# A change to a kernel

A Trainium2 kernel in Tile for eight cores. Each change is traced through the code before it is run; then its result is given, and at the end why.

## The inputs

From the reference program:

~~~python
D_MODEL = 2048
BATCH = 1
SEQ = 256
DEPTH = 1
MIX_WIDTH = D_MODEL
POOL_WIDTH = D_MODEL // 2
POOL_WINDOWS = (2, 4, 8, 16)
N_POOL_GROUPS = len(POOL_WINDOWS)
POOL_GROUP_DIM = POOL_WIDTH // N_POOL_GROUPS
HGRN_WIDTH = MIX_WIDTH - POOL_WIDTH
HGRN_EXPAND = 128
HGRN_HEADS = HGRN_WIDTH // HGRN_EXPAND
HGRN_HEAD_I = HGRN_WIDTH // HGRN_HEADS
HGRN_QK = HGRN_HEADS * HGRN_EXPAND
IN_WIDTH = POOL_WIDTH + 2 * HGRN_QK + 2 * HGRN_WIDTH
CHUNK = 64
D_FF = 5632
N_MOD = 9
EPS = 1e-6
kernel_name = "hybrid_pool_hgrn2_macaron_adaln"
_drawn_inputs = setup_float32
def setup_float32(seed: int = 0) -> dict:
    key = jax.random.key(0)
    ks = jax.random.split(key, 20)
    L, D = DEPTH, D_MODEL
    nrm = jax.random.normal
    return {
        "x": nrm(ks[0], (BATCH, SEQ, D), jnp.float32),
        "c": nrm(ks[1], (BATCH, D), jnp.float32),
        "w_ada": nrm(ks[2], (L, D, N_MOD * D), jnp.float32) * (0.5 * D ** -0.5),
        "b_ada": nrm(ks[3], (L, N_MOD * D), jnp.float32) * 0.01,
        "norm1_w": 1.0 + 0.02 * nrm(ks[4], (L, D), jnp.float32),
        "ffn1_gate": nrm(ks[5], (L, D, D_FF), jnp.float32) * D ** -0.5,
        "ffn1_up": nrm(ks[6], (L, D, D_FF), jnp.float32) * D ** -0.5,
        "ffn1_down": nrm(ks[7], (L, D_FF, D), jnp.float32) * D_FF ** -0.5,
        "norm2_w": 1.0 + 0.02 * nrm(ks[8], (L, D), jnp.float32),
        "w_in": nrm(ks[9], (L, D, IN_WIDTH), jnp.float32) * D ** -0.5,
        "pool_w": nrm(ks[10], (L, N_POOL_GROUPS, POOL_GROUP_DIM, POOL_GROUP_DIM), jnp.float32) * POOL_GROUP_DIM ** -0.5,
        "pool_scale": 1.0 + 0.1 * nrm(ks[11], (L, POOL_WIDTH), jnp.float32),
        "lb_logits": 0.1 * nrm(ks[12], (L + 1, HGRN_QK), jnp.float32),
        "gnorm_w": 1.0 + 0.02 * nrm(ks[13], (L, HGRN_HEAD_I), jnp.float32),
        "w_out": nrm(ks[14], (L, MIX_WIDTH, D), jnp.float32) * MIX_WIDTH ** -0.5,
        "norm3_w": 1.0 + 0.02 * nrm(ks[15], (L, D), jnp.float32),
        "ffn2_gate": nrm(ks[16], (L, D, D_FF), jnp.float32) * D ** -0.5,
        "ffn2_up": nrm(ks[17], (L, D, D_FF), jnp.float32) * D ** -0.5,
        "ffn2_down": nrm(ks[18], (L, D_FF, D), jnp.float32) * D_FF ** -0.5,
        "final_norm_w": 1.0 + 0.02 * nrm(ks[19], (D,), jnp.float32),
    }
def setup_float32(seed=0):
    import zlib
    import numpy as np
    out = dict(_drawn_inputs(seed))
    spreads = {}
    factors = {'b_ada': 5.355,
     'norm1_w': 8.0,
     'norm2_w': 8.0,
     'pool_scale': 9.099,
     'lb_logits': 8.0,
     'gnorm_w': 27.175,
     'norm3_w': 31.44,
     'final_norm_w': 25.599}
    for name, (base, spread) in spreads.items():
        noise = np.random.default_rng([zlib.crc32(name.encode()), seed]).standard_normal(out[name].shape)
        drawn = base * np.exp(spread * noise) if base else spread * noise
        out[name] = __import__('jax').numpy.asarray(drawn.astype(out[name].dtype))
    for name, factor in factors.items():
        out[name] = (out[name] * factor).astype(out[name].dtype)
    return out
def setup_inputs():
    return {k: jnp.asarray(v).astype(jnp.bfloat16) for k, v in setup_float32(0).items()}
~~~

## The kernel

This version passes the check below. Parts that the changes do not touch are left out, as marked.

~~~python
from contextlib import ExitStack
import numpy as np
import ml_dtypes
import concourse.bass as bass
import concourse.tile as tile
from concourse import mybir
BF = mybir.dt.bfloat16
F32 = mybir.dt.float32
AF = mybir.ActivationFunctionType
OP = mybir.AluOpType
AX = mybir.AxisListType
G = [list(range(8))]
D = 2048
EPS = 1e-6
WINDOWS = (2, 4, 8, 16)
LO_LEVELS = (16, 8, 4, 2, 1)
MESH = ("core_a", "core_b", "hbm")
def input_shard_spec():
    return {
        "ffn1_gate": (None, None, MESH),
        "ffn1_up": (None, None, MESH),
        "ffn1_down": (None, MESH, None),
        "ffn2_gate": (None, None, MESH),
        "ffn2_up": (None, None, MESH),
        "ffn2_down": (None, MESH, None),
    }
def _pool_table():
    t = np.arange(256)
    out = np.zeros((4, 256, 256), np.float32)
    for g, w in enumerate(WINDOWS):
        s = t[:, None]
        m = (s <= t[None, :]) & (s > t[None, :] - w)
        out[g] = m / np.minimum(t + 1, w)[None, :]
        out[g] -= np.eye(256)
    return out.astype(ml_dtypes.bfloat16)
def _mask_table():
    p = np.arange(128) % 32
    t = np.arange(32)
    m = np.zeros((128, 6, 32), np.float32)
    for l, b in enumerate(LO_LEVELS):
        same = (p[:, None] // (2 * b)) == (t[None, :] // (2 * b))
        m[:, l] = same & ((p[:, None] % (2 * b)) < b) & ((t[None, :] % (2 * b)) >= b)
    m[:, 5] = p[:, None] == t[None, :]
    return m.astype(ml_dtypes.bfloat16), (np.arange(128)[:, None] // 32 == np.arange(128)[None, :] // 32).astype(ml_dtypes.bfloat16)
def _decay_table():
    cols = []
    for B in LO_LEVELS + (64, 32):
        for t in range(128):
            m = t // (2 * B) * 2 * B + B - 1
            v = np.zeros(128, np.float32)
            if t > m:
                v[m + 1:t + 1] = 1
            else:
                v[t + 1:m + 1] = 1
            cols.append(v)
    for t in range(128):
        v = np.zeros(128, np.float32)
        v[t + 1:] = 1
        cols.append(v)
    for t in range(128):
        v = np.zeros(128, np.float32)
        v[:t + 1] = 1
        cols.append(v)
    return np.stack(cols, 1).astype(np.uint8)
def kernel(tc, ins, outs):
    nc = tc.nc
# ... lines 67 to 74 left out
    def load(out, in_, cost, after=None):
        d = nc.sync.dma_start(out=out, in_=in_)
        if after is not None:
            tc.add_manual_dep(
                d.ins, after.ins.name,
                mybir.DependencyInfo(mybir.DependencyClass.Sync, mybir.DependencyReason.DATA),
                reason="an exchange goes first")
        total = cost
        for prev, pc in reversed(issued):
            if total >= limit[0]:
                tc.add_manual_dep(
                    d.ins, prev.ins.name,
                    mybir.DependencyInfo(mybir.DependencyClass.Sync, mybir.DependencyReason.DATA),
                    reason="bulk loads stay few in flight")
                break
            total += pc
        issued.append((d, cost))
        return d
    with tc.sbuf_pool(name="one", bufs=1) as one, tc.sbuf_pool(name="rot", bufs=2) as rot, \
            tc.sbuf_pool(name="ada", bufs=3) as adap, \
            tc.psum_pool(name="gu", bufs=6) as pgu, tc.psum_pool(name="mm", bufs=2) as pmm, \
            tc.manual_schedule():
        def S(shape, dt, name):
            return one.tile(shape, dt, name=name)
        gu1 = gu2 = S([128, 16, 1408], BF, "wgu")
        wi = S([128, 5, 16, 128], BF, "wi")
        stage = ExitStack()
        cur = [stage.enter_context(tc.sbuf_pool(name="first", bufs=1))]
        def L(shape, dt, name):
            return cur[0].tile(shape, dt, name=name)
        def next_stage(name):
            stage.close()
            cur[0] = stage.enter_context(tc.sbuf_pool(name=name, bufs=1, reuse_waits="tile"))
        ident = S([128, 128], BF, "ident")
        smc = L([16, 128], BF, "smc")
        sma = L([20, 128], BF, "sma")
        smb = L([11, 128], BF, "smb")
        x_in = ins["x"][0]
        xt = L([128, 2, D], BF, "xt")
        table = nc.scalar.preload_act_table_set
        table("natural_log_exp_and_others")
        for T in range(2):
            load(xt[:, T, :], x_in[128 * T:128 * T + 128, :], 1.6)
        nc.scalar.dma_start(out=smc[:], in_=ins["c"][0].rearrange("(a b) -> a b", b=128))
        nc.scalar.dma_start(out=ident[:], in_=t_ident[:, :])
        pid = nc.partition_id()
        idle = S([128, 512], BF, "idle")
        nc.vector.memset(idle[:], 0.0)
        own = lambda ap: ap[bass.ds(pid * 256, 256)].rearrange("(a b) -> a b", b=128)
        bada = ins["b_ada"][0].rearrange("(j f) -> j f", j=9)
        for c in range(2):
            nc.gpsimd.dma_start(out=sma[9 * c:9 * c + 9, :], in_=bada[:, bass.ds(pid * 256 + 128 * c, 128)])
        nc.gpsimd.dma_start(out=sma[18:20, :], in_=own(ins["norm1_w"][0]))
        mask = S([128, 6, 32], BF, "mask")
        bmask = S([128, 128], BF, "bmask")
        ptab = S([128, 2, 256], BF, "ptab")
        decay = S([128, 1152], BF, "decay")
        decay8 = L([128, 1152], mybir.dt.uint8, "decay8")
        xo = L([128, 2, 256], BF, "xo")
        def late_smalls():
            sy = nc.scalar.dma_start
            sy(out=xo[:], in_=x_in[:, bass.ds(pid * 256, 256)].rearrange("(a p) d -> p a d", p=128))
            sy(out=smb[0:2, :], in_=own(ins["norm2_w"][0]))
            sy(out=smb[2:4, :], in_=own(ins["norm3_w"][0]))
            sy(out=smb[4:6, :], in_=own(ins["final_norm_w"]))
            sy(out=smb[6:7, :], in_=ins["gnorm_w"][:, :])
            sy(out=smb[7:9, :], in_=ins["lb_logits"][:, bass.ds(pid * 128, 128)])
            sy(out=smb[9:11, :], in_=ins["pool_scale"][0, bass.ds((pid // 2) * 256, 256)].rearrange("(a b) -> a b", b=128))
        def late_tables():
            sy = nc.gpsimd.dma_start
            sy(out=mask[:], in_=t_mask[:, :, :])
            sy(out=bmask[:], in_=t_bmask[:, :])
            sy(out=ptab[:], in_=t_pool[bass.ds(pid // 2, 1), :, :].rearrange("o (a p) t -> p (o a) t", p=128))
            sy(out=decay8[:], in_=t_decay[:, :])
            nc.gpsimd.tensor_copy(out=decay[:], in_=decay8[:])
        def keep_clock(n):
            ps = pmm.tile([128, 512], F32, name="mm")
            for _ in range(n):
                nc.tensor.matmul(ps[:], lhsT=idle[:, 0:128], rhs=idle[:], start=True, stop=True)
        ones = S([128, 128], BF, "ones")
        nc.vector.memset(ones[:], 1.0)
# ... lines 156 to 165 left out
        rb = [S([128, 8, 256], BF, f"rb{T}") for T in range(2)]
        ub = [S([128, 8, 260], BF, f"ub{T}") for T in range(2)]
        ub2 = [S([128, 8, 260], BF, f"ub2{T}") for T in range(2)]
        um = [S([128, 260], BF, f"um{T}") for T in range(2)]
        for T in range(2):
            nc.vector.memset(um[T][:], 0.0)
        mrecv = S([128, 8, 4], F32, "mrecv")
        ssrecv = [S([128, 8, 1], F32, f"ssrecv{i}") for i in range(4)]
        mod = S([128, 9, 2], F32, "mod")
        cols = S([128, 47], F32, "cols")
        cact = S([128, 16], BF, "cact")
        w_ada = ins["w_ada"][0]
        def ada_load(j, w=None, h0=0, h1=4, after=None):
            w = w or adap.tile([128, 16, 256], BF, name="wada")
            src = w_ada[:, bass.ds(pid * 256 + j * D, 256)].rearrange("(k p) f -> p k f", p=128)
            for h in range(h0, h1):
                load(w[:, 4 * h:4 * h + 4, :], src[:, 4 * h:4 * h + 4, :], 0.8, after)
                after = None
            return w
        def ada_mm(j, w, out=None):
            ps = pmm.tile([128, 512], F32, name="mm")
            for k in range(16):
                for c in range(2):
                    nc.tensor.matmul(ps[:, c:c + 1], lhsT=w[:, k, 128 * c:128 * c + 128], rhs=cact[:, k:k + 1],
                                     start=k + c == 0, stop=k + c == 16, skip_group_check=True)
            nc.vector.tensor_add(out=mod[:, j, :] if out is None else out, in0=ps[:, 0:2],
                                 in1=cols[:, 16:34].rearrange("p (c j) -> p c j", c=2)[:, :, j])
        wa = [ada_load(1), ada_load(0)]
        def rstd(out, ms, scale):
            nc.scalar.activation(out=out, in_=ms, func=AF.Ln, scale=scale, bias=epsc[:])
            return nc.scalar.activation(out=out, in_=out, func=AF.Exp, scale=-0.5)
        ss0 = L([128, 2], F32, "ss0")
        xnT = L([128, 16, 256], BF, "xnT")
        def x_stats(T):
            nc.scalar.activation(out=send[T][:].rearrange("p r t -> p (r t)"), in_=xt[:, T, :], func=AF.Square, accum_out=ss0[:, T:T + 1])
            rstd(ss0[:, T:T + 1], ss0[:, T:T + 1], 1.0 / D)
        def x_scale(T):
            nc.vector.tensor_scalar_mul(out=xt[:, T, :], in0=xt[:, T, :], scalar1=ss0[:, T:T + 1])
        def x_transpose(T, q):
            ps = pgu.tile([128, 8, 128], BF, name="gu")
            for k in range(8):
                kt = 8 * q + k
                nc.tensor.transpose(ps[:, k, :], xt[:, T, 128 * kt:128 * kt + 128], ident[:])
            nc.vector.tensor_copy(out=xnT[:, 8 * q:8 * q + 8, 128 * T:128 * T + 128], in_=ps[:])
        keep_clock(7)
        x_stats(0)
        x_stats(1)
        pst = pmm.tile([128, 1024], BF, name="mm")
        nc.tensor.transpose(pst[:, 0:16], smc[:], ident[0:16, 0:16])
        nc.vector.tensor_copy(out=cols[:, 0:16], in_=pst[:, 0:16])
        x_scale(0)
        pst = pmm.tile([128, 1024], BF, name="mm")
        nc.tensor.transpose(pst[:, 0:20], sma[:], ident[0:20, 0:20])
        nc.vector.tensor_copy(out=cols[:, 16:36], in_=pst[:, 0:20])
        identf = S([128, 128], F32, "identf")
        nc.vector.tensor_copy(out=identf[:], in_=ident[:])
        x_transpose(0, 0)
        ce = L([128, 16], F32, "ce")
        nc.scalar.activation(out=ce[:], in_=cols[:, 0:16], func=AF.Exp, scale=-1.0)
        nc.scalar.activation(out=ce[:], in_=ce[:], func=AF.Ln, bias=1.0)
        nc.scalar.activation(out=ce[:], in_=ce[:], func=AF.Exp, scale=-1.0)
        x_scale(1)
        x_transpose(0, 1)
        nc.vector.tensor_mul(out=cact[:], in0=ce[:], in1=cols[:, 0:16])
        x_transpose(1, 0)
        x_transpose(1, 1)
        def load_gu(w, gname, uname, p0=0, p1=16, after=None):
            for piece in range(p0, p1):
                e, gi = piece // 2, piece % 2
                ks = slice(2 * e, 2 * e + 2)
                src = ins[(gname, uname)[gi]][0].rearrange("(k p) f -> p k f", p=128)
                load(w[:, ks, 704 * gi:704 * gi + 704], src[:, ks, :], 1.1, after)
                after = None
        def load_down(nm):
            src = ins[nm][0]
            for k in (4, 3, 2, 1, 0):
                load(wd[:, k, :], src[64 + 128 * k:192 + 128 * k, :], 1.6)
            load(wd[64:128, 5, :], src[0:64, :], 0.8)
        def coll(n, shared):
            return tc.collective(replica_groups=G, shared_outs=[s[:] for s in shared], sems=n)
        def gather(cc, i, out, in_, pat="R p f -> S p R f"):
            inc = cc.remote_dma_broadcast_einops(out, in_, remote_sem=cc.sems[i], repeat=pat)
            cc.wait_inc(cc.sems[i], inc, acquire=[out])
        def a2a(cc, i, T):
            inc = cc.remote_dma_broadcast_einops(rb[T][:], send[T][:], remote_sem=cc.sems[i], rearrange="R p S f -> S p R f")
            cc.wait_inc(cc.sems[i], inc, acquire=[rb[T][:]])
        wo = S([128, 3, D], BF, "wo")
        pw = S([128, 256], BF, "pw")
        def tok(T):
            return slice(128 * T, 128 * T + 128)
        def act_in(buf, T, kt, n=128):
            o = 130 * (kt % 2)
            return buf[T][:, kt // 2, o:o + n]
        def reduce_half(T, gate):
            t1 = rot.tile([128, 4, 256], BF, name="t1")
            nc.vector.tensor_add(out=t1[:], in0=rb[T][:, 0:4, :], in1=rb[T][:, 4:8, :])
            yield
            t2 = rot.tile([128, 2, 256], BF, name="t2")
            nc.vector.tensor_add(out=t2[:], in0=t1[:, 0:2, :], in1=t1[:, 2:4, :])
            yield
            t3 = rot.tile([128, 2, 128], F32, name="t3")
            nc.vector.tensor_add(out=t3[:].rearrange("p c t -> p (c t)"), in0=t2[:, 0, :], in1=t2[:, 1, :])
            yield
            add_residual(t3[:], tok(T), gate)
        def add_residual(total, ts, gate):
            for c in range(2):
                nc.vector.scalar_tensor_tensor(out=xT[:, c, ts], in0=total[:, c, :], scalar=gate[:, c:c + 1],
                                               in1=xT[:, c, ts], op0=OP.mult, op1=OP.add)
        def pe_reduce(parts, n, big=False):
            ps = pgu.tile([128, 512], F32, name="gu") if big else pmm.tile([128, 512], F32, name="mm")
            for r in range(8):
                nc.tensor.matmul(ps[:, 0:2 * n], lhsT=ident[:], rhs=parts[:, r, :], start=r == 0, stop=r == 7)
            return ps[:, 0:2 * n].rearrange("p (c t) -> p c t", c=2)
        xa = S([128, 2, 128], F32, "xa")
        ga = S([128, 2], F32, "ga")
        def prepare_input(T, gate, amul):
            nc.vector.tensor_mul(out=ga[:], in0=gate, in1=amul)
            for c in range(2):
                nc.vector.tensor_scalar_mul(out=xa[:, c, :], in0=xT[:, c, tok(T)], scalar1=amul[:, c:c + 1])
        def next_input(cc, i, T, total, gate, buf):
            for c in range(2):
                last = nc.vector.scalar_tensor_tensor(out=um[T][:, 130 * c:130 * c + 128], in0=total[:, c, :], scalar=ga[:, c:c + 1],
                                                      in1=xa[:, c, :], op0=OP.mult, op1=OP.add)
            gather(cc, i, buf[T][:], um[T][:])
            add_residual(total, tok(T), gate)
            return last
        def squares(T):
            sq = rot.tile([128, 2, 128], BF, name="sq")
            nc.scalar.activation(out=sq[:], in_=xT[:, :, tok(T)], func=AF.Square)
            return sq
        def sumsq(sq):
            pss = pmm.tile([128, 512], F32, name="mm")
            for c in range(2):
                nc.tensor.matmul(pss[:, 0:1], lhsT=sq[:, c, :], rhs=ones[:, 0:1], start=c == 0, stop=c == 1)
            return pss
        def next_ss(cc, i, sq, recv):
            pss = sumsq(sq)
            so = rot.tile([128, 1], F32, name="so")
            nc.scalar.copy(out=so[:], in_=pss[:, 0:1])
            gather(cc, i, recv[:], so[:])
        def tok_rstd(src, out):
            nc.vector.tensor_reduce(out=out, in_=src, axis=AX.X, op=OP.add)
            return rstd(out, out, 1.0 / D)
        def bcast_rows(rc, name):
            ps = pmm.tile([128, 512], F32, name="mm")
            dg = rot.tile([128, 128], F32, name="dg")
            nc.vector.tensor_scalar_mul(out=dg[:], in0=identf[:], scalar1=rc)
            nc.tensor.matmul(ps[:, 0:128], lhsT=onesf[:], rhs=dg[:], start=True, stop=True)
            o = S([128, 128], F32, name)
            nc.scalar.copy(out=o[:], in_=ps[:, 0:128])
            return o
        def run(gen, n=99):
            for _ in range(n):
                if next(gen, gen) is gen:
                    return
# ... lines 321 to 324 left out
        def down(T, engs):
            early = []
            def part(q, ps, ks):
                for r in range(2):
                    for c in range(2):
                        kt = 2 * (2 * q + r) + c
                        for k in ks:
                            nc.tensor.matmul(ps[:, r, c, :], lhsT=wd[:, k, 128 * kt:128 * kt + 128], rhs=act[:, k, tok(T)],
                                             start=k == 4 and r + c == 0, stop=k == 5 and r + c == 2, skip_group_check=True)
            if T == 0:
                for q in range(2):
                    early.append(pgu.tile([128, 2, 2, 128], F32, name="gu"))
                    part(q, early[q], (4, 3, 2, 1))
            for q in range(4):
                if q < len(early):
                    ps = early[q]
                    part(q, ps, (0, 5))
                else:
                    ps = pgu.tile([128, 2, 2, 128], F32, name="gu")
                    part(q, ps, (4, 3, 2, 1, 0, 5))
                eng = nc.vector.tensor_copy if engs[q] == "v" else nc.scalar.copy
                evacs.append(eng(out=send[T][:, 2 * q:2 * q + 2, :], in_=ps[:].rearrange("p r c t -> p r (c t)")))
                yield
        shift_cols = [m[:].rearrange("p (c t) -> p c t", c=2)[:, :, 128] for m in um]
        with coll(7, [mrecv] + rb + ub + ssrecv[0:2]) as cc:
            msend = S([128, 4], F32, "msend")
            ada_mm(1, wa[0])
            nc.vector.scalar_tensor_tensor(out=msend[:, 0:2], in0=mod[:, 1, :], scalar=1.0, in1=cols[:, 34:36],
                                           op0=OP.add, op1=OP.mult)
            ada_mm(0, wa[1], msend[:, 2:4])
# ... lines 355 to 367 left out
            def silu(**kw):
                nc.scalar.activation(func=AF.Silu, **kw)
            def evac1(i, ps):
                if i == 5:
                    silu(out=sg1[64:128, 4, :], in_=ps[0:64, 0, :])
                    held.append(ps)
                    return
                lo = i - 1 if i else 5
                silu(out=sg1[0:64, i, :], in_=ps[64:128, 0, :])
                silu(out=sg1[64:128, lo, :], in_=ps[0:64, 0, :])
                nc.vector.tensor_mul(out=act[:, i, :], in0=ps[:, 1, :], in1=sg1[:, i, :])
                if i == 0:
                    nc.vector.tensor_mul(out=act[64:128, 5, :], in0=held[0][64:128, 0, :], in1=sg1[64:128, 5, :])
            tiles = {i: pgu.tile([128, 2, 256], F32, name="gu") for i in (4, 3, 2, 1, 5, 0)}
            def mm1(i, kt, st, sp):
                if i < 5:
                    for h in range(2):
                        nc.tensor.matmul(tiles[i][:, h, :], lhsT=gu1[:, kt, 768 * h + 128 * i:768 * h + 128 * i + 128],
                                         rhs=xnT[:, kt, :], start=st and h == 0, stop=sp and h == 1, skip_group_check=True)
                else:
                    nc.tensor.matmul(tiles[i][:, 0, :], lhsT=gu1[:, kt, 640:768], rhs=xnT[:, kt, :],
                                     start=st, stop=sp, skip_group_check=True)
            for kt in range(10):
                for i in range(6):
                    mm1(i, kt, kt == 0, False)
            for n, i in enumerate((5, 4, 3, 2, 1, 0)):
                for kt in range(10, 16):
                    mm1(i, kt, False, kt == 15)
                evac1(i, tiles[i])
                if n == 2:
                    pst2 = pmm.tile([128, 1024], BF, name="mm")
                    nc.tensor.transpose(pst2[:, 0:11], smb[:], ident[0:11, 0:11])
                    nc.vector.tensor_copy(out=cols[:, 36:47], in_=pst2[:, 0:11])
                    pso = pmm.tile([128, 2, 256], BF, name="mm")
                    for c in range(2):
                        for T in range(2):
                            nc.tensor.transpose(pso[:, c, 128 * T:128 * T + 128], xo[:, T, 128 * c:128 * c + 128], ident[:])
                    nc.vector.tensor_copy(out=xT[:], in_=pso[:])
            table("natural_log_exp_and_others")
            wa = [ada_load(2), ada_load(4), ada_load(3)]
            w_in = ins["w_in"][0]
            def load_mixer(p0, p1, after=None):
                for piece in range(p0, p1):
                    slot, h = piece // 4, piece % 4
                    j = (2, 1, 4, 3, 0)[slot]
                    src = w_in[:, bass.ds(pid * 128 + j * 1024, 128)].rearrange("(k p) f -> p k f", p=128)
                    load(wi[:, slot, 4 * h:4 * h + 4, :], src[:, 4 * h:4 * h + 4, :], 0.8, after)
                    after = None
            load_mixer(0, 10)
            run(down(0, "vsvs"))
            a2a(cc, 1, 0)
            dw = S([128, 2, 128], BF, "dw")
            for c in range(2):
                nc.vector.tensor_scalar_mul(out=dw[:, c, :], in0=ident[:], scalar1=cols[:, 40 + c:41 + c])
            lbt = S([128, 2], F32, "lbt")
            nc.vector.tensor_sub(out=lbt[:, 0:1], in0=cols[:, 43:44], in1=cols[:, 44:45])
            nc.scalar.activation(out=lbt[:, 0:1], in_=lbt[:, 0:1], func=AF.Exp)
            nc.vector.tensor_scalar_add(out=lbt[:, 0:1], in0=lbt[:, 0:1], scalar1=1.0)
            nc.vector.reciprocal(out=lbt[:, 0:1], in_=lbt[:, 0:1])
            nc.vector.tensor_scalar_max(out=lbt[:, 0:1], in0=lbt[:, 0:1], scalar1=1e-18)
            nc.vector.tensor_scalar(out=lbt[:, 1:2], in0=lbt[:, 0:1], scalar1=-1.0, scalar2=1.0, op0=OP.mult, op1=OP.add)
# ... lines 429 to 432 left out
            ada_mm(4, wa[1])
            nc.vector.scalar_tensor_tensor(out=amul[:, 1, :], in0=mod[:, 4, :], scalar=1.0, in1=cols[:, 36:38],
                                           op0=OP.add, op1=OP.mult)
            ada_mm(3, wa[2])
            nc.vector.tensor_copy(out=shift_cols[0], in_=mod[:, 3, :])
            run(dn, 1)
            prepare_input(0, half_g[:, 0, :], amul[:, 1, :])
            next_input(cc, 3, 0, pe_reduce(rb[0], 128), half_g[:, 0, :], ub)
            prepare_input(1, half_g[:, 0, :], amul[:, 1, :])
            sq = squares(0)
# ... lines 443 to 447 left out
            ps = pmm.tile([128, 512], F32, name="mm")
            nc.tensor.matmul(ps[:, 0:256], lhsT=ones[:], rhs=dw[:].rearrange("p c d -> p (c d)"), start=True, stop=True)
            nc.scalar.copy(out=wrow[:], in_=ps[:, 0:256])
            keep_clock(4)
            next_stage("mixer")
            AT = [L([128, 128], BF, f"AT{T}") for T in range(2)]
            for T in range(2):
                nc.gpsimd.memset(AT[T][:], 0.0)
            za, zb = {}, {}
            def z_mm(T, *slots):
                n = 129 - T
                if T not in za:
                    za[T] = pgu.tile([128, 512], F32, name="gu")
                    zb[T] = pgu.tile([128, 512], F32, name="gu")
                for s in slots:
                    for kt in range(16):
                        if s < 2:
                            nc.tensor.matmul(za[T][:, 130 * s:130 * s + n], lhsT=wi[:, s, kt, :], rhs=act_in(ub, T, kt, n),
                                             start=s == 0 and kt == 0, stop=s == 1 and kt == 15, skip_group_check=True)
                        elif s < 4:
                            o = 130 * (s - 2)
                            nc.tensor.matmul(zb[T][:, o:o + n], lhsT=wi[:, s, kt, :], rhs=act_in(ub, T, kt, n),
                                             start=s == 2 and kt == 0, stop=False, skip_group_check=True)
                        else:
                            nc.tensor.matmul(zb[T][:, 260:388], lhsT=act_in(ub, T, kt), rhs=wi[:, s, kt, :],
                                             start=False, stop=kt == 15, skip_group_check=True)
            rc2 = S([128, 2], F32, "rc2")
            rb2 = {}
            bia = L([128, 4], F32, "bia")
            nbi = L([128, 4], F32, "nbi")
            def bias_cols(ps, i):
                nc.vector.tensor_copy(out=bia[:, i:i + 2], in_=ps[:, 0:260].rearrange("p (c t) -> p c t", c=2)[:, :, 128])
                nc.vector.tensor_scalar_mul(out=nbi[:, i:i + 2], in0=bia[:, i:i + 2], scalar1=-1.0)
            def two(ap):
                return ap.rearrange("p (c t) -> p c t", c=2)
            def wide(T, ps, name):
                z = L([128, 2, 128], F32, f"{name}{T}")
                nc.vector.tensor_mul(out=z[:], in0=two(ps[:, 0:260])[:, :, 0:128],
                                     in1=rb2[T][:].unsqueeze(1).broadcast_to([128, 2, 128]))
                return z
            yq, yk, gg, zpt, vt, kkq, E = {}, {}, {}, {}, {}, {}, {}
            yp, yh, eg, vbs = {}, {}, {}, {}
            def chain(T):
                z = wide(T, za[T], "zfq")
                yield
                e = L([128, 2, 128], F32, f"efq{T}")
# ... lines 494 to 505 left out
                plf = pmm.tile([128, 1024], BF, name="mm")
                nc.tensor.transpose(plf[:, 0:128], lf[:], ident[:])
                lft = L([128, 128], BF, f"lft{T}")
                nc.vector.tensor_copy(out=lft[:], in_=plf[:, 0:128])
# ... lines 510 to 517 left out
                for h in range(2):
                    dps = pgu.tile([128, 512], F32, name="gu")
                    if h == 0:
                        nc.tensor.matmul(dps[:], lhsT=lft[:], rhs=decay[:, 0:512], start=True, stop=True)
                    elif T == 0:
                        nc.tensor.matmul(dps[:], lhsT=lft[:], rhs=decay[:, 512:1024], start=True, stop=True)
# ... lines 524 to 534 left out
                pd = pgu.tile([128, 512], F32, name="gu")
# ... lines 536 to 566 left out
                po_ = pgu.tile([128, 512], F32, name="gu")
                if T == 1:
                    nc.tensor.matmul(po_[:, 0:128], lhsT=vt[0][:], rhs=a01[:], start=True, stop=False)
                nc.tensor.matmul(po_[:, 0:128], lhsT=vt[T][:], rhs=AT[T][:], start=T == 0, stop=False)
                nc.tensor.matmul(po_[:, 0:128], lhsT=vt[T][:], rhs=ad[:].rearrange("p g t -> p (g t)"), start=False, stop=True)
                sqo = kkq[T][1]
                nc.scalar.activation(out=sqo[:], in_=po_[:, 0:128], func=AF.Square)
# ... lines 574 to 576 left out
                psn = pmm.tile([128, 512], F32, name="mm")
                nc.tensor.matmul(psn[:, 0:128], lhsT=ones[:], rhs=sqo[:], start=True, stop=True)
                ro = fl
                nc.scalar.activation(out=ro[:], in_=psn[:, 0:128], func=AF.Ln, scale=1.0 / 128, bias=epsc[:])
                nc.scalar.activation(out=ro[:], in_=ro[:], func=AF.Exp, scale=-0.5)
                yh[T] = lf
                nc.vector.scalar_tensor_tensor(out=yh[T][:], in0=og[:], scalar=cols[:, 42:43], in1=ro[:],
                                               op0=OP.mult, op1=OP.mult)
            def others(T):
                z = wide(T, zb[T], "zgv")
                e = eg[T] = L([128, 128], F32, f"eg{T}")
                nc.scalar.activation(out=e[:], in_=z[:, 0, :], func=AF.Exp, scale=-1.0, bias=nbi[:, 2:3])
                nc.scalar.activation(out=e[:], in_=e[:], func=AF.Ln, bias=1.0)
                nc.scalar.activation(out=e[:], in_=e[:], func=AF.Exp, scale=-1.0)
                vb = vbs[T] = L([128, 128], BF, f"vb{T}")
                nc.vector.tensor_scalar_add(out=vb[:], in0=z[:, 1, :], scalar1=bia[:, 3:4])
                yield
                pv = pmm.tile([128, 1024], BF, name="mm")
                nc.tensor.transpose(pv[:, 0:128], vb[:], ident[:])
                gg[T] = L([128, 128], BF, f"gg{T}")
                nc.vector.scalar_tensor_tensor(out=gg[T][:], in0=z[:, 0, :], scalar=bia[:, 2:3], in1=e[:], op0=OP.add, op1=OP.mult)
                vt[T] = L([128, 128], BF, f"vt{T}")
                nc.vector.tensor_copy(out=vt[T][:], in_=pv[:, 0:128])
            def pool(T):
                zpt[T] = L([128, 128], BF, f"zpt{T}")
                nc.scalar.mul(out=zpt[T][:], in_=zb[T][:, 260:388], mul=rc2[:, T:T + 1])
                yield
                pp = pmm.tile([128, 512], F32, name="mm")
                for s in range(T + 1):
                    nc.tensor.matmul(pp[:, 0:128], lhsT=zpt[s][:], rhs=ptab[:, s, tok(T)], start=s == 0, stop=s == T)
                pl = vbs[T]
                nc.vector.tensor_copy(out=pl[:], in_=pp[:, 0:128])
                yield
                py = pmm.tile([128, 2, 128], F32, name="mm")
                for h in range(2):
                    nc.tensor.matmul(py[:, h, :], lhsT=pw[:, 128 * h:128 * h + 128], rhs=pl[:], start=h == 0, stop=h == 1,
                                     skip_group_check=True)
                yp[T] = L([128, 2, 128], BF, f"yp{T}")
                for h in range(2):
                    nc.scalar.mul(out=yp[T][:, h, :], in_=py[:, h, :], mul=cols[:, 45 + h:46 + h])
            wops = {}
            def w_out_mm(T, part, engs=""):
                for q in range(4):
                    if part == 0:
                        wops[T, q] = pgu.tile([128, 2, 2, 128], F32, name="gu")
                    ps = wops[T, q]
                    for k, y in ((0, yp[T][:, 0, :]), (1, yp[T][:, 1, :])) if part == 0 else ((2, yh[T][:]),):
                        for r in range(2):
                            for c in range(2):
                                kt = 2 * (2 * q + r) + c
                                nc.tensor.matmul(ps[:, r, c, :], lhsT=wo[:, k, 128 * kt:128 * kt + 128], rhs=y,
                                                 start=k == 0 and r + c == 0, stop=k == 2 and r + c == 2, skip_group_check=True)
                    if part == 1:
                        eng = nc.vector.tensor_copy if engs[q] == "v" else nc.scalar.copy
                        last = eng(out=send[T][:, 2 * q:2 * q + 2, :], in_=ps[:].rearrange("p r c t -> p r (c t)"))
                return last if part else None
            def row_scale(T):
                tok_rstd(ssrecv[T][:].rearrange("p r o -> p o r"), rc2[:, T:T + 1])
                rb2[T] = bcast_rows(rc2[:, T:T + 1], f"rb2{T}")
            z_mm(0, 0, 1)
            row_scale(0)
            bias_cols(za[0], 0)
            cA = chain(0)
            run(cA, 2)
            sent = next_input(cc, 5, 1, pe_reduce(rb[1], 128), half_g[:, 0, :], ub)
            keep_clock(6)
            load_mixer(13, 20, sent)
            w_out = ins["w_out"][0]
            load(pw[:], ins["pool_w"][0].rearrange("g c d -> (g c) d")[bass.ds(pid * 128, 128), :], 0.2)
            for k, r in enumerate(((pid // 2) * 256, (pid // 2) * 256 + 128, pid * 128 + 1024)):
                for h in range(2):
                    hs = slice(1024 * h, 1024 * h + 1024)
                    load(wo[:, k, hs], w_out[bass.ds(r, 128), hs], 0.8)
            run(cA, 1)
            sq = squares(1)
            run(cA, 1)
            next_ss(cc, 6, sq, ssrecv[1])
            run(cA, 1)
            z_mm(0, 2)
            run(cA, 1)
        with coll(6, rb + ub2 + ssrecv[2:4]) as cc:
            wa = [ada_load(5), ada_load(7)]
            load_gu(gu2, "ffn2_gate", "ffn2_up", 0, 1)
            z_mm(1, 0)
            run(cA, 1)
            tok_rstd(ssrecv[1][:].rearrange("p r o -> p o r"), rc2[:, 1:2])
            z_mm(0, 3)
            run(cA, 1)
            bias_cols(zb[0], 2)
            oA = others(0)
            run(oA, 1)
            z_mm(1, 1)
            rb2[1] = bcast_rows(rc2[:, 1:2], "rb21")
            cB = chain(1)
            run(cB, 1)
            z_mm(0, 4)
            run(oA)
            pA = pool(0)
            run(pA, 1)
            run(cB, 1)
            run(pA, 1)
            run(cA, 1)
            z_mm(1, 2)
            run(pA)
            run(cB, 1)
            run(cA)
            z_mm(1, 3)
            run(cB, 1)
            z_mm(1, 4)
            run(cB, 1)
            oB = others(1)
            w_out_mm(0, 0)
            run(oB, 1)
            run(cB, 1)
            sent = w_out_mm(0, 1, "vsvs")
            a2a(cc, 0, 0)
            load_gu(gu2, "ffn2_gate", "ffn2_up", 1, 4, sent)
            run(cB, 1)
            run(cB, 1)
            run(oB)
            pB = pool(1)
            run(pB, 1)
            ada_mm(5, wa[0])
            run(pB, 1)
            run(cB, 1)
            ada_mm(7, wa[1])
            nc.vector.scalar_tensor_tensor(out=amul[:, 2, :], in0=mod[:, 7, :], scalar=1.0, in1=cols[:, 38:40],
                                           op0=OP.add, op1=OP.mult)
            prepare_input(0, mod[:, 5, :], amul[:, 2, :])
            keep_clock(1)
            sent = next_input(cc, 2, 0, pe_reduce(rb[0], 128, True), mod[:, 5, :], ub2)
            run(pB)
            run(cB)
            wa.append(ada_load(6, None, 0, 4, sent))
            load_gu(gu2, "ffn2_gate", "ffn2_up", 4, 6)
            prepare_input(1, mod[:, 5, :], amul[:, 2, :])
            sq = squares(0)
            w_out_mm(1, 0)
            sent = w_out_mm(1, 1, "vsvs")
            a2a(cc, 1, 1)
            load_gu(gu2, "ffn2_gate", "ffn2_up", 6, 16, sent)
            next_ss(cc, 3, sq, ssrecv[2])
            G_, U_ = (lambda i: 128 * i), (lambda i: 768 + 128 * i)
            MIX = 640
            banksA = [[MIX, G_(4), U_(4)], [G_(3), U_(3), G_(2), U_(2)], [G_(1), U_(1), G_(0), U_(0)]]
            banksB = [[MIX, G_(4), U_(4)], [G_(3), U_(3), G_(2)], [U_(2), G_(1), U_(1)], [G_(0), U_(0)]]
            pa = [pgu.tile([128, 512], F32, name="gu") for _ in banksA]
            pb = []
            def gu_mm(T, kt, bs):
                w, n = (128, 128) if T == 0 else (130, 129)
                for b in bs:
                    units = (banksA, banksB)[T][b]
                    for j, o in enumerate(units):
                        nc.tensor.matmul((pa, pb)[T][b][:, w * j:w * j + n], lhsT=gu2[:, kt, o:o + 128],
                                         rhs=act_in(ub2, T, kt, n), start=kt == 0 and j == 0,
                                         stop=kt == 15 and j == len(units) - 1, skip_group_check=True)
            rc3 = S([128, 2], F32, "rc3")
            rb3 = {}
# ... lines 735 to 753 left out
        def block(T, o):
            b, j = (where, whereB)[T][o]
            w = 128 + 2 * T
            return (pa, pb)[T][b][:, w * j:w * j + 128]
        def bias_col(col, o):
            b, j = whereB[o]
            nc.vector.tensor_copy(out=b3[:, col:col + 1], in_=pb[b][:, 130 * j + 128:130 * j + 129])
        def pair(T, i):
            (b, j), (b2, j2) = [(where, whereB)[T][o] for o in (G_(i), U_(i))]
            if b != b2:
                return block(T, G_(i)), block(T, U_(i))
            assert j2 == j + 1
            w = 128 + 2 * T
            return (pa, pb)[T][b][:, w * j:w * j + 2 * w].rearrange("p (n t) -> p n t", n=2)[:, :, 0:128]
        of = L([128, 3, 8, 256], BF, "of")
        gfs = [of[:].rearrange("p i r d -> p (i r d)").bitcast(F32)[:, 512 * i:512 * i + 512].rearrange("p (h a t) -> p h a t", h=2, a=2)
               for i in range(6)]
        def scale(T, i):
            gf = gfs[i]
            p = pair(T, i)
            if isinstance(p, tuple):
                for h in range(2):
                    nc.vector.tensor_mul(out=gf[:, h, T, :], in0=p[h], in1=rb3[T][:])
            else:
                nc.vector.tensor_mul(out=gf[:, :, T, :], in0=p, in1=rb3[T][:].unsqueeze(1).broadcast_to([128, 2, 128]))
# ... lines 779 to 806 left out
        pb += [pgu.tile([128, 512], F32, name="gu") for _ in range(3)] + [pmm.tile([128, 512], F32, name="mm")]
        for T, kt in ((1, 0), (1, 1), (1, 2), (1, 3), (0, 6), (0, 7), (0, 8), (0, 9), (1, 4), (1, 5), (0, 10), (0, 11),
                      (1, 6), (0, 12), (0, 13), (0, 14), (0, 15)):
# ... lines 810 to 826 left out
        def quarter(t, i):
            return t[:].rearrange("p r t -> p (r t)")[:, 1024 * i:1024 * i + 1024].rearrange("p (r t) -> p r t", r=8)
# ... lines 829 to 831 left out
        def down_late():
            tiles = []
            for ks in ((4, 3), (2, 1), (0, 5)):
                for q in range(4):
                    if ks[0] == 4:
                        tiles.append(pgu.tile([128, 2, 2, 128], F32, name="gu"))
# ... lines 838 to 847 left out
        def down64(i, engs):
            t0, n, snd = ranges[i][0:3]
            kt0 = 0
            for tiles, e in engs:
                ps = pgu.tile([128, 4, 2, 64], F32, name="gu")
# ... lines 853 to 862 left out
        with coll(6, rb + ub + [ub2[0]]) as cc:
            def exchange(i):
                snd, rcv = ranges[i][2:4]
                inc = cc.remote_dma_broadcast_einops(rcv, snd, remote_sem=cc.sems[i], rearrange="R p S f -> S p R f")
                cc.wait_inc(cc.sems[i], inc, acquire=[rcv])
            dg = L([128, 2, 128], BF, "dgate")
            last = {}
            def send_rows(i, pts):
                t0, n, _, _, dst, msg = ranges[i]
                w = 256 // len(pts)
                for j, pt in enumerate(pts):
                    sq = rot.tile([128, 2, 128], BF, name="sq")
                    nc.scalar.activation(out=sq[0:n].rearrange("p c t -> p (c t)")[:, 0:w], in_=pt, func=AF.Square, scale=D ** -0.5,
                                         accum_out=msg[0:n, 256 + 2 * j:258 + 2 * j].bitcast(F32))
                    last[i] = nc.vector.tensor_mul(out=msg[0:n, w * j:w * j + w], in0=pt, in1=wrow[0:n, w * j:w * j + w])
                gather(cc, 3 + i, dst[0:n].bitcast(F32), msg[0:n, :].bitcast(F32))
            def finish(i):
                t0, n, _, rcv, _, _ = ranges[i]
                t1 = rot.tile([128, 4, 256], BF, name="t1")[:, :, 0:2 * n]
                nc.vector.tensor_add(out=t1, in0=rcv[:, 0:4, :], in1=rcv[:, 4:8, :])
                t2 = rot.tile([128, 2, 256], BF, name="t2")[:, :, 0:2 * n]
                nc.vector.tensor_add(out=t2, in0=t1[:, 0:2, :], in1=t1[:, 2:4, :])
                t3 = rot.tile([128, 2, 128], F32, name="t3")[:, :, 0:n]
# ... lines 886 to 893 left out
                pt = pgu.tile([128, 256], BF, name="gu")
# ... lines 895 to 897 left out
            def finish_last(i):
                t0, n, _, rcv, _, _ = ranges[i]
                pts = [pgu.tile([128, 512], F32, name="gu")[0:n, 0:128] for _ in range(2)]
                for c in range(2):
                    nc.tensor.matmul(pts[c], lhsT=xT[:, c, t0:t0 + n], rhs=identf[:], start=True, stop=False)
                for c in range(2):
                    for r in range(8):
                        nc.tensor.matmul(pts[c], lhsT=rcv[:, r, n * c:n * c + n], rhs=dg[:, c, :], start=False, stop=r == 7)
                yield
                send_rows(i, pts)
            def scale_rows(i):
                t0, n, _, _, dst, _ = ranges[i]
                r = rc4[0:n, i:i + 1]
                nc.vector.tensor_reduce(out=r, in_=dst[0:n].bitcast(F32)[:, :, 128:129 + (i == 2)], axis=AX.XY, op=OP.add)
                yield
                nc.scalar.activation(out=r, in_=r, func=AF.Ln, bias=epsc[0:n, :])
                nc.scalar.activation(out=r, in_=r, func=AF.Exp, scale=-0.5)
                nc.vector.tensor_scalar_mul(out=of[0:n, i, 0:6, :], in0=dst[0:n, 0:6, 0:256], scalar1=r)
                nc.scalar.mul(out=of[0:n, i, 6:8, :], in_=dst[0:n, 6:8, 0:256], mul=r)
            def store(i):
                t0, n = ranges[i][0:2]
                d = nc.sync.dma_start(out=outs[0][0, t0:t0 + n, :], in_=of[0:n, i].rearrange("p r d -> p (r d)"))
                if i == 0:
                    tc.add_manual_dep(
                        d.ins, last[2].ins.name,
                        mybir.DependencyInfo(mybir.DependencyClass.Sync, mybir.DependencyReason.DATA),
                        reason="an exchange goes first")
# ... lines 925 to 956 left out
~~~

## The check

Each version is built for the chip and then run in the instruction-level simulator with its race detector on. The run must end, and the outputs must be finite and agree with the reference within bounds. A version can fail by a data race, a semaphore race, a deadlock, NaN or inf, wrong values, a read of memory that it has not written, or a refusal by the build. The simulator fills memory that was never written with NaN and refuses most reads of bytes that still belong to an earlier tile. Tile gives a tile its slot at its first write; tiles of one tag take their slots in the order in which the code first writes them, while other ready work may be reordered; a deadlock over slots is found when the kernel is built.

## Change 1, to the kernel above

~~~diff
--- before.py
+++ after.py
@@ -97,7 +97,8 @@
         def S(shape, dt, name):
             return one.tile(shape, dt, name=name)
         gu1 = gu2 = S([128, 16, 1408], BF, "wgu")
-        wi = S([128, 5, 16, 128], BF, "wi")
+        wi = S([128, 4, 16, 128], BF, "wi")
+        wp = S([128, 16, 256], BF, "wp")
         stage = ExitStack()
         cur = [stage.enter_context(tc.sbuf_pool(name="first", bufs=1))]
         def L(shape, dt, name):
@@ -108,7 +109,7 @@
         ident = S([128, 128], BF, "ident")
         smc = L([16, 128], BF, "smc")
         sma = L([20, 128], BF, "sma")
-        smb = L([11, 128], BF, "smb")
+        smb = L([10, 128], BF, "smb")
         x_in = ins["x"][0]
         xt = L([128, 2, D], BF, "xt")
         table = nc.scalar.preload_act_table_set
@@ -139,7 +140,7 @@
             sy(out=smb[4:6, :], in_=own(ins["final_norm_w"]))
             sy(out=smb[6:7, :], in_=ins["gnorm_w"][:, :])
             sy(out=smb[7:9, :], in_=ins["lb_logits"][:, bass.ds(pid * 128, 128)])
-            sy(out=smb[9:11, :], in_=ins["pool_scale"][0, bass.ds((pid // 2) * 256, 256)].rearrange("(a b) -> a b", b=128))
+            sy(out=smb[9:10, :], in_=ins["pool_scale"][:, bass.ds(pid * 128, 128)])
         def late_tables():
             sy = nc.gpsimd.dma_start
             sy(out=mask[:], in_=t_mask[:, :, :])
@@ -172,7 +173,7 @@
         mrecv = S([128, 8, 4], F32, "mrecv")
         ssrecv = [S([128, 8, 1], F32, f"ssrecv{i}") for i in range(4)]
         mod = S([128, 9, 2], F32, "mod")
-        cols = S([128, 47], F32, "cols")
+        cols = S([128, 46], F32, "cols")
         cact = S([128, 16], BF, "cact")
         w_ada = ins["w_ada"][0]
         def ada_load(j, w=None, h0=0, h1=4, after=None):
@@ -249,8 +250,8 @@
         def a2a(cc, i, T):
             inc = cc.remote_dma_broadcast_einops(rb[T][:], send[T][:], remote_sem=cc.sems[i], rearrange="R p S f -> S p R f")
             cc.wait_inc(cc.sems[i], inc, acquire=[rb[T][:]])
-        wo = S([128, 3, D], BF, "wo")
-        pw = S([128, 256], BF, "pw")
+        wo = S([128, 2, D], BF, "wo")
+        pw = S([128, 2, 128], BF, "pw")
         def tok(T):
             return slice(128 * T, 128 * T + 128)
         def act_in(buf, T, kt, n=128):
@@ -396,8 +397,8 @@
                 evac1(i, tiles[i])
                 if n == 2:
                     pst2 = pmm.tile([128, 1024], BF, name="mm")
-                    nc.tensor.transpose(pst2[:, 0:11], smb[:], ident[0:11, 0:11])
-                    nc.vector.tensor_copy(out=cols[:, 36:47], in_=pst2[:, 0:11])
+                    nc.tensor.transpose(pst2[:, 0:10], smb[:], ident[0:10, 0:10])
+                    nc.vector.tensor_copy(out=cols[:, 36:46], in_=pst2[:, 0:10])
                     pso = pmm.tile([128, 2, 256], BF, name="mm")
                     for c in range(2):
                         for T in range(2):
@@ -409,14 +410,19 @@
             def load_mixer(p0, p1, after=None):
                 for piece in range(p0, p1):
                     slot, h = piece // 4, piece % 4
-                    j = (2, 1, 4, 3, 0)[slot]
+                    if slot == 4:
+                        src = w_in[:, bass.ds((pid // 2) * 256, 256)].rearrange("(k p) f -> p k f", p=128)
+                        load(wp[:, 4 * h:4 * h + 4, :], src[:, 4 * h:4 * h + 4, :], 0.8, after)
+                        after = None
+                        continue
+                    j = (2, 1, 4, 3)[slot]
                     src = w_in[:, bass.ds(pid * 128 + j * 1024, 128)].rearrange("(k p) f -> p k f", p=128)
                     load(wi[:, slot, 4 * h:4 * h + 4, :], src[:, 4 * h:4 * h + 4, :], 0.8, after)
                     after = None
             load_mixer(0, 10)
             run(down(0, "vsvs"))
             a2a(cc, 1, 0)
-            dw = S([128, 2, 128], BF, "dw")
+            dw = L([128, 2, 128], BF, "dw")
             for c in range(2):
                 nc.vector.tensor_scalar_mul(out=dw[:, c, :], in0=ident[:], scalar1=cols[:, 40 + c:41 + c])
             lbt = S([128, 2], F32, "lbt")
@@ -469,8 +475,9 @@
                             nc.tensor.matmul(zb[T][:, o:o + n], lhsT=wi[:, s, kt, :], rhs=act_in(ub, T, kt, n),
                                              start=s == 2 and kt == 0, stop=False, skip_group_check=True)
                         else:
-                            nc.tensor.matmul(zb[T][:, 260:388], lhsT=act_in(ub, T, kt), rhs=wi[:, s, kt, :],
-                                             start=False, stop=kt == 15, skip_group_check=True)
+                            for c, z in enumerate((za[T], zb[T])):
+                                nc.tensor.matmul(z[:, 260:388], lhsT=act_in(ub, T, kt), rhs=wp[:, kt, 128 * c:128 * c + 128],
+                                                 start=False, stop=kt == 15, skip_group_check=True)
             rc2 = S([128, 2], F32, "rc2")
             rb2 = {}
             bia = L([128, 4], F32, "bia")
@@ -598,34 +605,35 @@
                 vt[T] = L([128, 128], BF, f"vt{T}")
                 nc.vector.tensor_copy(out=vt[T][:], in_=pv[:, 0:128])
             def pool(T):
-                zpt[T] = L([128, 128], BF, f"zpt{T}")
-                nc.scalar.mul(out=zpt[T][:], in_=zb[T][:, 260:388], mul=rc2[:, T:T + 1])
+                zpt[T] = L([128, 2, 128], BF, f"zpt{T}")
+                nc.scalar.mul(out=zpt[T][:, 0, :], in_=za[T][:, 260:388], mul=rc2[:, T:T + 1])
+                nc.vector.tensor_scalar_mul(out=zpt[T][:, 1, :], in0=zb[T][:, 260:388], scalar1=rc2[:, T:T + 1])
                 yield
                 pp = pmm.tile([128, 512], F32, name="mm")
-                for s in range(T + 1):
-                    nc.tensor.matmul(pp[:, 0:128], lhsT=zpt[s][:], rhs=ptab[:, s, tok(T)], start=s == 0, stop=s == T)
-                pl = vbs[T]
-                nc.vector.tensor_copy(out=pl[:], in_=pp[:, 0:128])
-                yield
-                py = pmm.tile([128, 2, 128], F32, name="mm")
-                for h in range(2):
-                    nc.tensor.matmul(py[:, h, :], lhsT=pw[:, 128 * h:128 * h + 128], rhs=pl[:], start=h == 0, stop=h == 1,
-                                     skip_group_check=True)
-                yp[T] = L([128, 2, 128], BF, f"yp{T}")
-                for h in range(2):
-                    nc.scalar.mul(out=yp[T][:, h, :], in_=py[:, h, :], mul=cols[:, 45 + h:46 + h])
+                for c in range(2):
+                    for s in range(T + 1):
+                        nc.tensor.matmul(pp[:, 128 * c:128 * c + 128], lhsT=zpt[s][:, c, :], rhs=ptab[:, s, tok(T)],
+                                         start=s + c == 0, stop=c == 1 and s == T, skip_group_check=True)
+                pl = L([128, 2, 128], BF, f"pl{T}")
+                nc.vector.tensor_copy(out=pl[:].rearrange("p c t -> p (c t)"), in_=pp[:, 0:256])
+                yield
+                py = pmm.tile([128, 512], F32, name="mm")
+                for c in range(2):
+                    nc.tensor.matmul(py[:, 0:128], lhsT=pw[:, c, :], rhs=pl[:, c, :], start=c == 0, stop=c == 1)
+                yp[T] = L([128, 128], BF, f"yp{T}")
+                nc.scalar.mul(out=yp[T][:], in_=py[:, 0:128], mul=cols[:, 45:46])
             wops = {}
-            def w_out_mm(T, part, engs=""):
-                for q in range(4):
+            def w_out_mm(T, part, engs="", qs=range(4)):
+                for q in qs:
                     if part == 0:
                         wops[T, q] = pgu.tile([128, 2, 2, 128], F32, name="gu")
                     ps = wops[T, q]
-                    for k, y in ((0, yp[T][:, 0, :]), (1, yp[T][:, 1, :])) if part == 0 else ((2, yh[T][:]),):
+                    for k, y in ((0, yp[T][:]),) if part == 0 else ((1, yh[T][:]),):
                         for r in range(2):
                             for c in range(2):
                                 kt = 2 * (2 * q + r) + c
                                 nc.tensor.matmul(ps[:, r, c, :], lhsT=wo[:, k, 128 * kt:128 * kt + 128], rhs=y,
-                                                 start=k == 0 and r + c == 0, stop=k == 2 and r + c == 2, skip_group_check=True)
+                                                 start=k == 0 and r + c == 0, stop=k == 1 and r + c == 2, skip_group_check=True)
                     if part == 1:
                         eng = nc.vector.tensor_copy if engs[q] == "v" else nc.scalar.copy
                         last = eng(out=send[T][:, 2 * q:2 * q + 2, :], in_=ps[:].rearrange("p r c t -> p r (c t)"))
@@ -642,8 +650,9 @@
             keep_clock(6)
             load_mixer(13, 20, sent)
             w_out = ins["w_out"][0]
-            load(pw[:], ins["pool_w"][0].rearrange("g c d -> (g c) d")[bass.ds(pid * 128, 128), :], 0.2)
-            for k, r in enumerate(((pid // 2) * 256, (pid // 2) * 256 + 128, pid * 128 + 1024)):
+            load(pw[:], ins["pool_w"][0].rearrange("g c d -> (g c) d")[bass.ds((pid // 2) * 256, 256), bass.ds((pid % 2) * 128, 128)]
+                 .rearrange("(c p) d -> p c d", p=128), 0.4)
+            for k, r in enumerate((pid * 128, pid * 128 + 1024)):
                 for h in range(2):
                     hs = slice(1024 * h, 1024 * h + 1024)
                     load(wo[:, k, hs], w_out[bass.ds(r, 128), hs], 0.8)
@@ -681,16 +690,18 @@
             run(cB, 1)
             run(cA)
             z_mm(1, 3)
+            oB = others(1)
+            w_out_mm(0, 0, qs=(0, 1))
             run(cB, 1)
-            z_mm(1, 4)
+            w_out_mm(0, 1, "vsvs", (0, 1))
             run(cB, 1)
-            oB = others(1)
-            w_out_mm(0, 0)
-            run(oB, 1)
-            run(cB, 1)
-            sent = w_out_mm(0, 1, "vsvs")
+            w_out_mm(0, 0, qs=(2, 3))
+            sent = w_out_mm(0, 1, "vsvs", (2, 3))
             a2a(cc, 0, 0)
             load_gu(gu2, "ffn2_gate", "ffn2_up", 1, 4, sent)
+            run(cB, 1)
+            run(oB, 1)
+            z_mm(1, 4)
             run(cB, 1)
             run(cB, 1)
             run(oB)
~~~

### Trace

1. The diff, hunk by hunk.
 - `wi` goes from 5 slots to 4, and `wp` [128,16,256] bf16 is new in `one`.
 - `smb` goes from 11 rows to 10. `pool_scale` now loads one row, 9, from `pid * 128`.
 - `cols` goes from 47 to 46 columns.
 - `wo` goes from 3 rows of D to 2. `pw` becomes [128,2,128].
 - The transpose of `smb` is 10 wide and copied to `cols[:, 36:46]`.
 - `load_mixer` slot 4 fills `wp` from `(pid // 2) * 256`.
 - `dw` moves from `S` to `L`.
 - `z_mm` slot 4 writes columns 260:388 of both `za[T]` and `zb[T]`.
 - `pool` works on two input halves and one output half. `w_out_mm` has k = 0, 1 and a `qs` argument.
 - `pw` and `wo` load other rows.
 - In the schedule, `z_mm(1, 4)` and `oB` step 1 move later, and `w_out_mm(0, ...)` is split into two pairs of q.

2. Mathematics of the pool branch. A group is 256 channels and there are four groups, so `pid // 2` names the group. `wp` holds the group's 256 input columns; for pid = 5 they are columns 512 to 767. `pw` takes rows 512:768 and columns 128:256, so the output channels are 512 + 128 = 640 = `pid * 128`. `pool_scale` at 640 and `wo` rows 640 and 640 + 1024 match. For pid = 7 the rows are 768:1024 and the columns 128:256, inside 1024 and 256. Formerly a core gave a partial sum over inputs for all 256 outputs; now it gives a full sum for 128 outputs. The exchange sums over cores either way, so the total is the same.

3. Does the shift term go missing for the pool slot? `_pool_table` gives window weights summing to 1, less the identity, so a constant per channel cancels. Using `act_in(ub, T, kt)` without column 128 stays right.

4. Columns of `smb`. Rows 0 to 9 land in `cols` 36 to 45: norm2 36–37, norm3 38–39, final 40–41, gnorm 42, lb 43–44, scale 45. Printed readers use 36:38, 38:40, 40+c, 42, 43, 44 and now 45:46. All ten rows of `smb` are written by `late_smalls`. The bf16 transpose writes an even count of 10 at unit step, so its pairs fill whole words.

5. PSUM bits in `za`. For T = 0, `z_mm(0, 0, 1)` starts at s = 0, kt = 0, which per the Trainium skill's PSUM page clears the bits of the whole 2 KiB bank over the quadrants written. It then writes columns 0:129 and 130:259. `z_mm(0, 4)` writes 260:388 with `start=False`: kt = 0 finds clear bits and overwrites, kt = 1 to 15 add. Is the `stop` at s = 1 harmful? The same page says `last_mm` has no observable effect. For T = 1, `z_mm(1, 0)` starts the bank, `z_mm(1, 1)` adds to it, and slot 4 follows. No other start touches the tile. `zb[1]` behaves likewise.

6. PSUM bits in `pp`. T = 0: c = 0 starts, c = 1 has s + c = 1, so it overwrites clear columns 128:256. T = 1: (c,s) = (0,0) starts, (0,1) adds, (1,0) overwrites clear columns, (1,1) adds and stops. `py` is one group, c = 0 start and c = 1 stop. Values are right.

7. Bank conflicts. `wide(T, za[T], ...)` and `bias_cols` read `za` on VectorE, and PE later writes the same bank in slot 4. These are one tile, so Tile serialises that pair of engines by bank. In `pool`, ScalarE reads `za` while VectorE reads `zb`: two banks. `oB` step 1 reads `zb[1]` before `z_mm(1, 4)` writes it; the same tracker orders it, and the hardware allows a synchronised read inside a group.

8. Slots of tag `gu`, six in all. `za[T]` now lives until `pool(T)` step 1. Can this starve someone?
 - Chain 0: steps 3 to 5 run with `za[0]` held, 5 free. `z_mm(0, 2)` adds `zb[0]` and `z_mm(1, 0)` adds `za[1]`, leaving 3 for steps 7 and 8. `pA` step 1 then frees `za[0]` and `zb[0]`, before `z_mm(1, 2)` takes a slot.
 - Chain 1, step 4: `za[1]`, `zb[1]` and two `wops` are held, 2 free. Then `w_out_mm(0, 1, "vsvs", (0, 1))` frees two with `yh[0]`, finished in `run(cA)`. Step 5 has 4 free. The second pair takes 2 and is evacuated at once. Steps 6 to 8 have 4 free.
 - How much does a chain hold? The older order placed four `wops` plus `zb[1]` after step 5 and ran step 6 there, so at most one chain tile spans that point. Printed tiles are two `dps`, `pd` and `po_`. Two free slots, as in step 4, would serve the `dps` pair. Part of `chain` is left out, so holders hidden there are not settled; the printed lines show no cycle.

9. Order of producers. `yp[0]` is complete at `run(pA)`, before `w_out_mm(0, 0, qs=(0, 1))`. `yh[0]` is set in `run(cA)`, before part 1. Does chain 1 step 6 need `oB` step 1, now later? Chain 0 ran eight steps before `oA` existed, so steps up to 8 need nothing from `others`. `vt[1]` and `gg[1]` come from `run(oB)`, after step 8 in both versions. `engs[q]` with q = 2, 3 indexes a string of four; `sent` comes from the call with q = 2, 3, the last evacuation.

10. `send[0]` is written earlier for q = 0, 1. Its previous reader is the first `a2a(cc, 1, 0)`, tracked by Tile as a read of the tile. The new `a2a(cc, 0, 0)` follows all four evacuations. Semaphore indices and counts are untouched.

11. `dw` in `first`: its last printed reader is the matmul to `ps[:, 0:256]`, before `next_stage("mixer")`. New tiles over its bytes wait by `reuse_waits="tile"`. `pl` has its own bytes, so `vbs[T]` loses a writer.

12. Space. `wi` + `wp` grows by 4096 bytes per partition, `wo` shrinks by 4096, `dw` leaves 512 in `one`. In `first`, `dw` adds 512, net about zero. In `mixer`, `zpt` adds 512, `pl` 1024, `yp` drops 512: net about +512 against the lost `dw`. The total cannot be formed, and growth is small.

13. Legality. The `pw` DMA has a [128,2,128] destination with partitions in dim 0; the blocking is on the DRAM side. `wp` pieces 16 to 19 fill kt 0:16 before `z_mm(0, 4)`, ordered by Tile. VectorE `tensor_scalar_mul` has one PSUM input.

14. Forecast. The riskiest new access is the late `start=False` write to `za[T][:, 260:388]`; the bank-wide clear at s = 0 closes it. The residual risk is slot starvation through unseen chain lines. A pass is expected.

Verdict before the run: it passes the check (chance of passing: 82 in 100).

### Result

The version passed the check.

## Why change 1 passed

A near version deadlocked:

~~~text
concourse.bass_interp.DeadlockException: Deadlock detected!
Tile gu_1398 (needed by I-1399, InstMatmult from kernel.py::528) is waiting for a slot of tag 'gu' (without tag= or offset=, a tile's tag is its name) of pool 'gu' (bufs=6); all of that tag's slots are held by gu_1158, gu_1159, gu_1370, gu_1375, gu_1380, gu_1385.
If the tiles on a line above must be live at the same time, raise bufs= for their tag or give some of them another tag.
Core 0, ins I-1400, InstActivation from kernel.py::534 deadlocked waiting for instruction I-1399, InstMatmult from kernel.py::528 to complete in instruction I-1400
[cut]
~~~

From that version to this one:

~~~diff
--- before.py
+++ after.py
@@ -624,6 +624,6 @@
                 nc.scalar.mul(out=yp[T][:], in_=py[:, 0:128], mul=cols[:, 45:46])
             wops = {}
-            def w_out_mm(T, part, engs=""):
-                for q in range(4):
+            def w_out_mm(T, part, engs="", qs=range(4)):
+                for q in qs:
                     if part == 0:
                         wops[T, q] = pgu.tile([128, 2, 2, 128], F32, name="gu")
@@ -692,8 +692,10 @@
             z_mm(1, 3)
             oB = others(1)
-            w_out_mm(0, 0)
+            w_out_mm(0, 0, qs=(0, 1))
             run(cB, 1)
+            w_out_mm(0, 1, "vsvs", (0, 1))
             run(cB, 1)
-            sent = w_out_mm(0, 1, "vsvs")
+            w_out_mm(0, 0, qs=(2, 3))
+            sent = w_out_mm(0, 1, "vsvs", (2, 3))
             a2a(cc, 0, 0)
             load_gu(gu2, "ffn2_gate", "ffn2_up", 1, 4, sent)
~~~

The easiest place to break is tag `gu`, with `bufs=6`. Slot 4 of `z_mm` now writes `z[:, 260:388]` in `za[1]` as well as `zb[1]`, and `pool(1)` reads both, so both tiles stay live well past `z_mm(1, 3)`. In the kernel before the change `za[1]` carried no pool columns and its last printed reader was `wide`. Four `wops` plus `zb[1]` then made five holders.

The near version called `w_out_mm(0, 0)` whole. Its message lists six holders: `gu_1158` and `gu_1159`, the consecutive pair that `z_mm` makes as `za[1]` and `zb[1]` and that `pool(1)` has still to read, then `gu_1370` to `gu_1385` in steps of five, which fits four `wops` of one tile and four matmuls each. One of the two `run(cB, 1)` calls that follow needs `gu_1398`; counting printed lines, the matmul named is the first `dps` one. The frees come only later in the code: `w_out_mm(0, 1, "vsvs")` evacuates the `wops`, and its matmuls are traced after I-1399 on the same engine.

In this version `qs=(0, 1)` takes two slots, leaving two for chain 1. `w_out_mm(0, 1, "vsvs", (0, 1))` returns them before the second pair is taken. The rule, from the message: live tiles of a tag must not exceed `bufs`.

The trace in hindsight. The forecast was right. Step 8 decided it: `za[1]`, `zb[1]` and two `wops` held, two free, then four free after the first pair is evacuated. The near run's list of six holders bears out this count, with four `wops` in place of two. Step 8 rested on left-out lines of `chain` for which step writes `dps`; the near message puts that write after `w_out_mm(0, 0)` but does not say in which of the two `run(cB, 1)` calls, and by step 8's count either has at least two slots free in this version. The pass settles step 8's doubt about hidden holders and step 12's unformed space total. It does not settle the chip's behaviour of step 5's bit rule, which rests on the Trainium skill's PSUM page.

To carry over. When a change makes a PSUM tile carry extra columns that are read later, recount that tag's live tiles at every later generator step, and check that the evacuation freeing a slot stands before the next first write that needs it.
